# A change to a kernel

A Trainium2 kernel in raw Bass. Each change is traced through the code before it is run; then its result is given, and at the end why.

## The inputs

From the reference program:

~~~python
D_MODEL = 1024
BATCH = 1
SEQ = 512
DEPTH = 2
GRID_W = 64
CTX_LEN = 256
EPS = 1e-6
N_MOD = 6
HY_WIDTH = 512
HY_ORDER = 2
HY_BANDS = 16
HY_EMB = 1 + 2 * HY_BANDS
HY_FFN = 64
SHORT_K = 3
HY_FAST_DECAY = 0.3
HY_SLOW_DECAY = 1.5
HY_TARGET = 1e-2
MLA_HEADS = 8
QK_NOPE = 64
QK_ROPE = 32
V_DIM = 64
Q_LORA = 384
KV_LORA = 256
ROPE_PAIRS = QK_ROPE // 4
ROPE_BASE = 10000.0
ATTN_SCALE = (QK_NOPE + QK_ROPE) ** -0.5
Q_BLOCK = 128
N_GROUPS = 8
EXP_PER_GROUP = 8
N_EXPERTS = N_GROUPS * EXP_PER_GROUP
TOP_K = 2
D_EXPERT = 256
MOE_BLOCK = 128
HY_COLS = (HY_ORDER + 1) * HY_WIDTH
MLA_END = HY_COLS + Q_LORA + KV_LORA + QK_ROPE
IN_COLS = MLA_END + 2 * D_MODEL
kernel_name = "hyena_mla_hier_moe_dit_trunk"
~~~

The reference program's inputs, by name, type and shape:

~~~text
x: float32 [1, 512, 1024]
c: float32 [1, 1024]
ctx: float32 [1, 256, 1024]
c_ctx: float32 [1024]
w_ada: float32 [2, 1024, 6144]
b_ada: float32 [2, 6144]
norm1_g: float32 [2, 1024]
w_in: float32 [2, 1024, 4256]
q_norm_g: float32 [2, 384]
kv_norm_g: float32 [2, 256]
w_uq: float32 [2, 384, 768]
w_ukv: float32 [2, 256, 1024]
sc_w: float32 [2, 3, 1536]
sc_b: float32 [2, 1536]
flt_w1: float32 [2, 33, 64]
flt_b1: float32 [2, 64]
flt_freq: float32 [2, 64]
flt_w2: float32 [2, 64, 64]
flt_b2: float32 [2, 64]
flt_w3: float32 [2, 64, 2048]
flt_bias: float32 [2, 2, 512]
w_hy_o: float32 [2, 512, 1024]
w_mla_o: float32 [2, 512, 1024]
w_out: float32 [2, 1024, 1024]
norm2_g: float32 [2, 1024]
w_router_g: float32 [2, 1024, 8]
b_router_g: float32 [2, 8]
w_router_e: float32 [2, 1024, 64]
b_router_e: float32 [2, 64]
w_gate_e: float32 [2, 64, 1024, 256]
w_up_e: float32 [2, 64, 1024, 256]
w_down_e: float32 [2, 64, 256, 1024]
final_g: float32 [1024]
~~~

## The kernel

This version passes the check below. Parts that the changes do not touch are left out, as marked.

~~~python
import itertools
import math
from contextlib import ExitStack, contextmanager
import concourse.bass as bass
from concourse import mybir
import numpy as np
F32 = mybir.dt.float32
I32 = mybir.dt.int32
ACT = mybir.ActivationFunctionType
ALU = mybir.AluOpType
AX = mybir.AxisListType
P = 128
D = 1024
KC = D // P
SEQ, CTX = 512, 256
TOK = SEQ + CTX
# ... lines 17 to 27 left out
HEADS, NOPE, ROPE, VD = 8, 64, 32, 64
QK = NOPE + ROPE
QL, KVL = 384, 256
QC, KVC = QL // P, KVL // P
# ... lines 32 to 129 left out
    for _ in range(n):
# ... lines 131 to 145 left out
def prepare_stage(nc, m, a, consts, dram, rows_l, rows_g):
# ... lines 147 to 154 left out
    for _, _, t, _ in items:
# ... lines 156 to 168 left out
    place = {what: n for n, what in enumerate(shared)}
# ... lines 170 to 180 left out
    with stage(nc, "prep", sems, bufs) as (block, s):
# ... lines 182 to 185 left out
        def bank(n):
# ... lines 187 to 228 left out
        def _(pe):
# ... lines 230 to 238 left out
            def ada_columns(g):
                pe.wait_ge(s["rows_evac"], g + 1)
                for j in range(per):
                    last = nc.tensor.transpose(m.ps[:, g % 2, j * P:(j + 1) * P], s["rows"][:, g % 2, j * P:(j + 1) * P], m.ident[:])
                last.then_inc(s["cols_done"], 1)
            def bank_free(n):
                if n < 2:
                    return
                kind, k, g = shared[n - 2]
                if kind == "taps":
# ... lines 249 to 253 left out
            def taps(k):
                i, l, t, o = items[k]
                for g in range(NF):
# ... lines 257 to 260 left out
                    nc.tensor.matmul(m.ps[:, bank(n), 0:lengths[k]], s["w3"][of_layer(l), at:at + P],
                                     s["h"][of_layer(l), t * SEQ:t * SEQ + lengths[k]], start=True, stop=True).then_inc(s["h3_done"], 1)
            def turn(k):
                pe.wait_ge(s["taps_done"], k + 1)
                for g in range(2 * tiles[k]):
# ... lines 266 to 268 left out
                    for q in range(HC):
                        last = nc.tensor.transpose(m.ps[:, bank(n), q * P:(q + 1) * P], taps_of[:, k % 2, part, q, j * P:(j + 1) * P], m.ident[:])
                    last.then_inc(s["tr_done"], 1)
            def transform(k, j, is_sin):
# ... lines 273 to 282 left out
                if t == 0:
                    for second, terms in enumerate(TAPS_STEPS[j, is_sin]):
                        for x, (e, residue) in enumerate(terms):
# ... lines 286 to 294 left out
            nc.tensor.transpose(m.ps[:, 3, 0:RG_ALL], s["table"][0:RG_ALL, DEPTH], m.ident[0:RG_ALL, 0:RG_ALL]).then_inc(s["c_turned"], 1)
# ... lines 296 to 305 left out
            for l in range(DEPTH):
                last = nc.tensor.transpose(m.ps[:, 2, l * P:l * P + R_ALL], s["table"][0:R_ALL, l], m.ident[0:R_ALL, 0:R_ALL])
# ... lines 308 to 352 left out
        def _(act):
# ... lines 354 to 364 left out
            def backward(k):
                act.wait_ge(s["inverse_done"], k + 1)
                for q in range(HC):
                    b = taps_of[:, k % 2, 1, q, 0:lengths[k]]
                    nc.scalar.mul(b, b, rn[:, k % 2, HC + q:HC + q + 1]).then_inc(s["t_done"], 1)
            def turned_out(k):
# ... lines 371 to 373 left out
                for g in range(0, 2 * tiles[k], 2):
                    part, j = divmod(g, tiles[k])
                    act.wait_ge(s["tr_done"], turned[k] + g + 1)
                    nc.scalar.activation(f[:, part, j], m.ps[:, bank(place["turn", k, g])], ACT.Copy).then_inc(s["tr_evac_a"], 1)
            def other(k, j, part):
# ... lines 379 to 385 left out
                nc.scalar.activation(s["other"][:, part], m.ps[:, 6 + part], ACT.Copy).then_inc(s["other_done"], 1)
            def evacuate(g):
# ... lines 388 to 390 left out
                nc.scalar.activation(s["rows"][:, g % 2], m.ps[:, g % 2], ACT.Copy).then_inc(s["rows_evac"], 1)
# ... lines 392 to 401 left out
            act.dma_start(m.ident[:], consts["ident"]).then_inc(s["c_in"], 16)
# ... lines 403 to 411 left out
            for l in range(DEPTH):
                last = nc.scalar.activation(m.cols[:, l, 0:R_ALL], m.ps[:, 2, l * P:l * P + R_ALL], ACT.Copy)
# ... lines 414 to 458 left out
        def _(dve):
            link = Chain(dve, s["dve"])
            def decayed(k):
# ... lines 462 to 466 left out
                for g in range(NF):
                    e, q = divmod(g, HC)
                    dve.wait_ge(s["h3_done"], NF * k + g + 1)
                    nc.vector.tensor_tensor(taps_of[:, k % 2, e, q, 0:lengths[k]], m.ps[:, bank(place["taps", k, g]), 0:lengths[k]],
# ... lines 471 to 485 left out
            def split(k):
# ... lines 487 to 489 left out
                link(nc.vector.tensor_tensor(g[:, 0, :, 0], g[:, 0, :, 0], m.cols[:, l, col:col + HC], ALU.add))
                nc.vector.scalar_tensor_tensor(g[:, 1, :, 0:n], g[:, 1, :, 0:n], -2.0, g[:, 0, :, 0:n], ALU.mult, ALU.add).then_inc(s["taps_done"], 1)
            def turned_out(k):
# ... lines 493 to 495 left out
                for g in range(1, 2 * tiles[k], 2):
                    part, j = divmod(g, tiles[k])
                    dve.wait_ge(s["tr_done"], turned[k] + g + 1)
                    nc.vector.tensor_copy(f[:, part, j], m.ps[:, bank(place["turn", k, g])]).then_inc(s["tr_evac_v"], 1)
            def fold(k, j, part):
# ... lines 501 to 503 left out
                if items[k][2] == 0:
# ... lines 505 to 514 left out
                    kept, turned_sum = (even[:, 0], even[:, 1]), (m.ps[:, 4 + part], m.ps[:, 6 + part])
                    for p in range(2):
                        if part == 0:
                            nc.vector.tensor_tensor(out[:, p, p, 0], kept[p], turned_sum[p], ALU.add)
                            last = nc.vector.tensor_tensor(out[:, p, 1 - p, 0], kept[p], turned_sum[p], ALU.subtract)
                        else:
                            nc.vector.tensor_tensor(out[:, p, 0, 1], turned_sum[p], kept[p], ALU.add)
                            last = nc.vector.tensor_tensor(out[:, p, 1, 1], turned_sum[p], kept[p], ALU.subtract)
# ... lines 523 to 535 left out
            def biases(l):
                dve.wait_ge(s["mod_done"], (l + 1) * BLOCKS)
                for t in range(2):
                    last = nc.vector.tensor_tensor(m.mod[:, l, t], m.mod[:, l, t], m.cols[:, l, R_ADA:R_ADA + N_MOD * KC], ALU.add)
                link(last)
                for t in range(2):
                    for k, (part, row) in enumerate(((1, R_G1), (4, R_G2))):
                        nc.vector.scalar_tensor_tensor(m.gain[:, l, t, k], m.mod[:, l, t, part * KC:(part + 1) * KC],
                                                       1.0, m.cols[:, l, row:row + KC], ALU.add, ALU.mult)
# ... lines 545 to 607 left out
def first_norm_stage(nc, m, dram, prefetch):
# ... lines 609 to 611 left out
    with stage(nc, "norm1", sems, bufs) as (block, s):
        def evacuated(eng, past):
            eng.wait_ge(s["evac_a"], (past + 1) // 2)
            if past // 2:
                eng.wait_ge(s["evac_v"], past // 2)
# ... lines 617 to 627 left out
        def _(pe):
            for k, (t, at, n) in enumerate(streams):
# ... lines 630 to 640 left out
            for l in range(DEPTH):
                nc.tensor.transpose(m.ps[0:2 * N_MOD * KC, 0, l * P:(l + 1) * P], m.mod[:, l].rearrange("p t n -> p (t n)"), m.ident[:])
            nc.tensor.transpose(m.ps[0:4 * DEPTH * KC, 0, 2 * P:3 * P], m.gain.rearrange("p l t k c -> p (l t k c)"),
                                m.ident[:]).then_inc(s["mod_turned"], 1)
        @block.scalar
        def _(act):
            for k, (t, at, n) in enumerate(streams):
# ... lines 648 to 652 left out
            for k, n in ((0, 2 * N_MOD * KC), (1, 2 * N_MOD * KC), (2, 4 * DEPTH * KC)):
                last = nc.scalar.activation(s["mod"][0:n, k], m.ps[0:n, 0, k * P:(k + 1) * P], ACT.Copy)
            last.then_inc(s["mod_kept"], 1)
        @block.vector
        def _(dve):
            for j in range(TT):
                nc.vector.tensor_scalar_mul(s["diag"][:, j], m.ident[:], m.first_r[:, j:j + 1]).then_inc(s["diag_done"], 1)
            for k, (t, at, n) in enumerate(streams):
# ... lines 661 to 664 left out
BLEND_SIGNALS = ["g_in", *(f"y{j}_in" for j in range(TT)), "weights_spread", "sum_done", "gain_done", "added", "sq_done", "chain", "root_done", "scaled",
                 "tr_done", "evac_a", "evac_v", "out_done", "out_stored"]
ACT_CHUNKS = 4
def blend(nc, m, l, a, dram, s, homes, streams, out):
# ... lines 669 to 672 left out
    gated, scaled, sq = homes["gated"], homes["scaled"], homes["sq"]
# ... lines 674 to 687 left out
    def sync(sp):
        sp.wait_ge(s["late_done"], 1)
        for j, (t, tile) in enumerate(work):
# ... lines 691 to 698 left out
    def gpsimd(pool):
        for j, (t, tile) in enumerate(work):
            for k in range(2):
                nc.gpsimd.tensor_scalar(spread[:, j, k], m.ident[:], m.weight[:, k, tile:tile + 1], None, ALU.mult).then_inc(s["weights_spread"], 1)
    def residual(pe, j):
        for half in range(2):
            nc.tensor.matmul(m.ps[:, 2 * j + half], m.ident[:], m.resid[:, work[j][1], half * 512:(half + 1) * 512], start=True, stop=False)
# ... lines 706 to 710 left out
    def tensor(pe):
# ... lines 712 to 721 left out
        def turn(j):
            pe.wait_ge(s["scaled"], j + 1)
# ... lines 724 to 726 left out
            for c in range(KC):
                last = nc.tensor.transpose(m.ps[:, 4 + 2 * (j % 2) + c // 4, (c % 4) * P:(c % 4 + 1) * P], scaled[:, j % 2, c * P:(c + 1) * P], m.ident[:])
# ... lines 729 to 742 left out
    def scalar(act):
# ... lines 744 to 754 left out
        def scale(j):
# ... lines 756 to 758 left out
            nc.scalar.mul(scaled[:, j % 2], m.resid[:, work[j][1]], r[:, j:j + 1]).then_inc(s["scaled"], 1)
# ... lines 760 to 835 left out
def hyena_in_stage(nc, m, l, w_in, streams, early, then):
# ... lines 837 to 844 left out
    with stage(nc, f"hyin{l}", ["t1_done", "t2_done", "t3_done", "t4_done", "s1_done", "s2_done", "s3_done", "s4_done",
# ... lines 846 to 851 left out
        def col(row, i):
            return m.cols[:, l, row + i:row + i + 1]
# ... lines 854 to 859 left out
        def before(eng, name, n):
# ... lines 861 to 868 left out
        def _(pool):
            for i in range(NP):
                a11, a12, a21, a22 = weights(i)
                weights_in(pool, i)
                before(pool, "p5_done", i)
                nc.gpsimd.tensor_tensor(s1, a21, a22, ALU.add).then_inc(s["s1_done"], 1)
                pool.wait_ge(s["s1_done"], i + 1)
                before(pool, "p6_done", i)
                nc.gpsimd.tensor_tensor(s2, s1, a11, ALU.subtract).then_inc(s["s2_done"], 1)
                pool.wait_ge(s["s2_done"], i + 1)
                before(pool, "p3_done", i)
# ... lines 880 to 882 left out
        def _(pe):
            def product(bank, lhs, rhs):
                for k in range(KH):
                    ins = nc.tensor.matmul(m.ps[:, bank, 0:H], lhs[:, k], rhs[:, k], start=k == 0, stop=k == KH - 1)
                return ins
            def transposes(i):
# ... lines 889 to 891 left out
                for t, at, n in streams:
                    step = RESIDUES["xc"[t]]
                    by_residue = s["conv"][:, i % 2, at:at + n].rearrange("p (x r q) -> p q x r", r=P, q=step)
                    for j in range(n // P):
                        residue, x = divmod(j, n // P // step)
                        last = nc.tensor.transpose(m.ps[:, 4 + t, j * P:(j + 1) * P], by_residue[:, residue, x], m.ident[:])
                last.then_inc(s["tr_done"], 1)
            for i in range(NP):
# ... lines 900 to 902 left out
                before(pe, "u3_done", i)
                product(B1, a11, u11).then_inc(s["p1_done"], 1)
                before(pe, "c11_done", i)
                product(B2, a12, u21).then_inc(s["p2_done"], 1)
                pe.wait_ge(s["s4_done"], i + 1)
                before(pe, "c12_done", i)
# ... lines 909 to 911 left out
                before(pe, "u2_done", i)
# ... lines 913 to 917 left out
                before(pe, "u4_done", i)
                before(pe, "c22_done", i)
# ... lines 920 to 925 left out
                before(pe, "c21_done", i)
# ... lines 927 to 931 left out
        def _(act):
            def turned_out(k):
                act.wait_ge(s["tr_done"], k + 1)
                dst = m.v if k < HC else m.x1
                for half in range(2):
                    a, b = 4 * half, min(4 * half + 4, tiles)
                    if a < b:
                        ins = nc.scalar.activation(dst[:, a:b, (k % HC) * P:(k % HC + 1) * P],
                                                   m.ps[:, 4 + half, 0:(b - a) * P].rearrange("p (j c) -> p j c", c=P),
                                                   ACT.Copy)
# ... lines 942 to 949 left out
            for i in range(NP):
                act.wait_ge(s["p1_done"], i + 1)
                before(act, "c21_done", i)
                nc.scalar.activation(s["p1"][:], m.ps[:, B1, 0:H], ACT.Copy).then_inc(s["p1_kept"], 1)
# ... lines 954 to 1009 left out
            short_conv(NT - 1)
def conv_shape(name):
    n = (SEQ, CTX)[int(name[-1])]
    if name in ("dft0", "idft0"):
        return [P, 2 * XT, P]
    return [P, 2, n // P // 2, 2, HW] if name[0] == "h" else [P, 4, n // P // 2, n // 2]
def conv_load(sp, early, name, l, o, consts, dram):
    buf, loaded = early[name]
    kind, t = name[:-1], int(name[-1])
    src = dram["h"][l][t][o] if kind == "h" else (consts[f"{kind}_c"].rearrange("e (j p) k -> p e j k", p=P) if t else
                                                  consts[f"{kind}_x"].rearrange("e p k -> p e k"))
    sp.dma_start(buf[:], src).then_inc(loaded, 16)
LAT_KR, LAT_KV, LAT_COLS = QL, QL + ROPE, QL + ROPE + KVL
# ... lines 1023 to 1035 stand in the diff
    for i in range(n_jobs):
        if i >= 1:
            issued.append(("inverse", i - 1))
        issued += [("latent", n) for n in ahead[i]]
        if i + 1 < n_jobs:
            issued.append(("forward", i + 1))
        issued += [("latent", n) for n in behind[i]]
    issued.append(("inverse", n_jobs - 1))
    steps, pending = [], []
    for what, n in issued:
        steps.append((what, n))
        steps += [("turn", k) for k in pending]
        pending = [n] if what == "latent" else []
    return steps + [("turn", k) for k in pending]
def latent_loads(sp, l, w_in, latent, k):
    w, loaded = latent["w"], latent["in"]
    src = w_in[l].rearrange("(c p) n -> p c n", p=P)
    if k:
        sp.dma_start(w[:, :, LAT_KV:LAT_COLS], src[:, :, Q0 + QL:KR0]).then_inc(loaded[1], 16)
    else:
        sp.dma_start(w[:, :, 0:QL], src[:, :, Q0:Q0 + QL]).then_inc(loaded[0], 16)
        sp.dma_start(w[:, :, LAT_KR:LAT_KV], src[:, :, KR0:G0]).then_inc(loaded[0], 16)
def conv_stage(nc, m, l, streams, consts, dram, early, w_in, latent, then):
    HALF = HW // 2
# ... lines 1060 to 1062 left out
    order0 = {(t, half): i for i, (t, _, _, o, half) in enumerate(jobs) if o == 0}
    sems = ["dft1_in", "idft0_in", "idft1_in", "h1_in", "fwd_done", "other_done", "z_done", "z_joined", "products_done", "u_done", "sine_done", "dve", "y_done", "inv_done", "evac",
            "latent_done", "sums_done", "halves_set", "var_done", "r_done", "scaled", "turned", "kept", "blank"]
    late = [o == 1 and order0[t, half] == i - 2 for i, (t, _, _, o, half) in enumerate(jobs)]
    pooled = [i for i in range(NJ - 1) if not late[i + 1]]
    kinds, ahead, behind = latent_plan(l)
    steps, NU = latent_steps(ahead, behind), len(kinds)
    own = [name for t, _, _ in streams for name in (f"dft{t}", f"h{t}", f"idft{t}") if name not in early]
    bufs = [(name, conv_shape(name)) for name in own]
    chunks = XT // 2
    bufs += [("other", [P, chunks, 2 * HALF]), ("z", [P, 2, chunks, 2, HALF]), ("t", [P, 2, chunks, 2, HALF]),
             ("u", [P, 2, chunks, 2, HALF]), ("y", [P, 2, 2, chunks, 2, HALF]), ("g", [P, QC]), ("ss", [P, NU]), ("var", [P, NU]), ("r", [P, NU]), ("half", [P, 1])]
    with stage(nc, f"conv{l}", sems, bufs) as (block, s):
        data = {**early, **{name: (s[name], s[f"{name}_in"]) for name in own}}
        def lat(chunk, past):
            row, at = 2 + chunk // 2, SEQ + (chunk % 2) * P
            return m.yh[:, row, at:at + (past - chunk) * P]
# ... lines 1080 to 1086 stand in the diff
            for name in own:
                conv_load(sp, data, name, l, 0, consts, dram)
            latent_loads(sp, l, w_in, latent, 0)
            for t, _, _ in streams:
                sp.wait_ge(s["products_done"], order0[t, 1] + 1)
                sp.wait_ge(s["u_done"], order0[t, 1] + 1)
                conv_load(sp, data, f"h{t}", l, 1, consts, dram)
            sp.wait_ge(s["latent_done"], NU)
            then(sp)
        @block.tensor
        def _(pe):
            def forward(i):
                t, at, n, o, half = jobs[i]
                J, tok0, cols = n // P // 2, at // P, slice(half * HALF, (half + 1) * HALF)
# ... lines 1101 to 1107 left out
                if t == 0:
                    for e, residue in enumerate(FORWARD):
                        last = nc.tensor.matmul(m.ps[:, e // 2, (e % 2) * HALF:(e % 2 + 1) * HALF], dft[:, e], src[:, tok0 + residue, cols],
# ... lines 1111 to 1113 left out
                for j in range(J):
                    for e in range(4):
                        for x in range(J):
                            last = nc.tensor.matmul(m.ps[:, 2 * j + e // 2, (e % 2) * HALF:(e % 2 + 1) * HALF],
                                                    dft[:, e, x, j * P:(j + 1) * P],
                                                    src[:, tok0 + PARITY[e] * J + x, cols], start=x == 0, stop=x == J - 1)
                last.then_inc(s["fwd_done"], 1)
            def inverse(i):
# ... lines 1122 to 1129 left out
                if t == 0:
                    sums = y.rearrange("p s x c n -> p s (x c) n")
                    for q in range(1 if o == 0 else 2):
                        for residue in range(XT):
                            for fun, (sign, slot) in enumerate((COSINE_SUM[residue], SINE_SUM[residue])):
# ... lines 1135 to 1142 left out
                    return
                for q in range(2 * J if o == 0 else 2):
                    for parity in (range(2) if o else (q // J,)):
                        parts = ((0, 0), (1, 3)) if parity == 0 else ((0, 2), (1, 1))
                        k = 0
                        for part, e in parts:
                            for x in range(J):
                                if o == 0:
                                    out, lhs, rhs = (m.ps[:, b + q // 2, (q % 2) * HALF:(q % 2 + 1) * HALF],
                                                     mat[:, e, x, (q % J) * P:(q % J + 1) * P], y[:, parity, x, part])
                                else:
                                    out, lhs, rhs = (m.ps[:, b + q, parity * n // 2:(parity + 1) * n // 2],
                                                     y[:, parity, x, part, q * P:(q + 1) * P], mat[:, e, x])
                                last = nc.tensor.matmul(out, lhs, rhs, start=k == 0, stop=k == 2 * J - 1)
# ... lines 1157 to 1180 stand in the diff
                run[what](n)
# ... lines 1182 to 1191 stand in the diff
                if n >= 1:
# ... lines 1193 to 1215 stand in the diff
                act.wait_ge(s["fwd_done"], i + 1)
                if i >= 1:
                    act.wait_ge(s["z_done"], i)
                nc.scalar.activation(s["other"][:, 0:J], m.ps[:, 1:2 * J:2], ACT.Copy).then_inc(s["other_done"], 1)
            nc.scalar.mul(s["g"][:], m.cols[:, l, R_QG:R_QG + QC], SCALE)
            run = {"forward": other, "latent": normalised, "turn": keep}
            for what, n in steps:
                if what in run:
                    run[what](n)
        @block.gpsimd
        def _(pool):
            def roots(n):
                if n == 0:
                    pool.wait_ge(s["halves_set"], 1)
# ... lines 1230 to 1239 left out
            nc.gpsimd.memset(lat(3, 4)[:, 0:NOPE], 0.0).then_inc(s["blank"], 1)
            for i in range(NJ):
                for n in ahead[i]:
# ... lines 1243 to 1245 left out
                for n in behind[i]:
                    roots(n)
        @block.vector
        def _(dve):
            link = Chain(dve, s["dve"])
            def unfold(i):
                t, at, n, o, half = jobs[i]
                J = n // P // 2
# ... lines 1254 to 1266 left out
            def products(i):
                t, at, n, o, half = jobs[i]
                J = n // P // 2
# ... lines 1270 to 1288 left out
            def sums(i):
                t, at, n, o, half = jobs[i]
                J = n // P // 2
# ... lines 1292 to 1345 left out
def attention_loads(eng, l, i, a, early):
    wq, wk, loaded = early
    wq_src = a["w_uq"][l].rearrange("(c p) (h k) -> p c h k", p=P, k=QK)
    wk_src = a["w_ukv"][l].rearrange("(c p) (h k) -> p c h k", p=P, k=NOPE + VD)
    def run(h):
        eng.dma_start(wq[:, h, :, 0:QK], wq_src[:, :, i * 2 + h]).then_inc(loaded[h], 16)
        eng.dma_start(wk[:, h], wk_src[:, :, i * 2 + h, 0:NOPE]).then_inc(loaded[h], 16)
    return run
def attention_stage(nc, m, l, a, streams_q, early, values_w, rope_in, then):
# ... lines 1355 to 1360 left out
        for at, k0, nk in ((0, 0, TOK), (GQ, 0, TOK)) + (((SEQ, SEQ, CTX),) if ctx_q else ()):
# ... lines 1362 to 1367 left out
    kinds = ("qx0", "qx1", "kx", "kc") + (("qc",) if ctx_q else ())
    NK = len(kinds)
# ... lines 1370 to 1377 left out
    with stage(nc, f"attn{l}", ["swapped", "key_copied", "v_done", "v_evac", "proj_done", "rot_done", "proj_act", "rotated",
# ... lines 1379 to 1388 left out
        def with_group_end(u):
            return [g for g, (*_, past) in enumerate(groups) if past == u]
# ... lines 1391 to 1398 left out
        def _(pool):
            def swaps(i):
                for h in range(2):
                    pool.wait_ge(loaded[h], i * 32 + 32)
                    raw = wq[:, h, :, NOPE:QK].rearrange("p c (a h k) -> p c a h k", a=2, h=2)
                    swap = wq[:, h, :, QK:P].rearrange("p c (a h k) -> p c a h k", a=2, h=2)
                    for b in range(2):
                        for a in range(2):
                            nc.gpsimd.tensor_copy(swap[:, :, a, b], raw[:, :, a, 1 - b]).then_inc(s["swapped"], 1)
# ... lines 1408 to 1411 left out
            nc.gpsimd.memset(m.key[NOPE:QK, :, 0:SEQ], 0.0).then_inc(s["key_zeroed"], 1)
# ... lines 1413 to 1418 left out
            nc.gpsimd.tensor_copy(s["key"][NOPE:P, :, 0:SEQ], m.key[NOPE:P, :, 0:SEQ]).then_inc(s["key_copied"], 1)
            pool.wait_ge(s["key_copied"], 1)
            nc.gpsimd.tensor_copy(s["key"][NOPE:QK, :, SEQ:TOK], m.key[NOPE:QK, :, SEQ:TOK]).then_inc(s["key_copied"], 1)
# ... lines 1422 to 1434 left out
        def _(pe):
            def project(i, k):
                n = NK * i + k
                kind = kinds[k]
# ... lines 1439 to 1444 left out
                if kind[:2] == "qx":
                    h = k
                    for c in range(QC):
                        last = nc.tensor.matmul(m.ps[:, 7], wq[:, h, c], m.qn[:, c, 0:SEQ], start=c == 0, stop=c == QC - 1)
                elif kind == "qc":
                    for h in range(2):
                        for c in range(QC):
                            last = nc.tensor.matmul(m.ps[:, 7, h * CTX:(h + 1) * CTX], wq[:, h, c], m.qn[:, c, SEQ:TOK], start=c == 0, stop=c == QC - 1)
                else:
                    at, n_k = (0, SEQ) if kind == "kx" else (SEQ, CTX)
                    for c in range(KVC):
                        for h in range(2):
                            last = nc.tensor.matmul(m.ps[h * NOPE:(h + 1) * NOPE, 7, 0:n_k], wk[:, h, c], m.kvn[:, c, at:at + n_k],
# ... lines 1458 to 1478 left out
            def transposes(u):
# ... lines 1480 to 1487 left out
                for k in range(nk // P):
                    kb = k if k < na else k - na
                    last = nc.tensor.transpose(m.ps[:, 4 if k < na else 5, kb * P:(kb + 1) * P], s["p"][:, u % 4, k * P:(k + 1) * P], m.ident[:])
                last.then_inc(s["tr_done"], 1)
            def values(g):
                i, at, k0, nk, past = groups[g]
                pe.wait_ge(s["ta_done"], past)
                pe.wait_ge(s["tv_done"], past)
# ... lines 1496 to 1502 left out
            def token_values(j):
# ... lines 1504 to 1507 left out
                for c in range(KVC):
                    last = nc.tensor.matmul(m.ps[:, 4 + j % 2], m.kvn[:, c, j * P:(j + 1) * P], wv[:, c], start=c == 0, stop=c == KVC - 1)
# ... lines 1510 to 1525 left out
        def _(act):
            def keep(i, k):
                kind = kinds[k]
                act.wait_ge(s["proj_done"], NK * i + k + 1)
                par = i % 2
                if kind[:2] == "qx":
                    act.wait_ge(s["rot_done"], 2 * i + k + 1)
                    nc.scalar.activation(s["q"][0:QK, par, k, 0:SEQ], m.ps[0:QK, 7], ACT.Copy).then_inc(s["proj_act"], 1)
                elif kind == "qc":
                    for h in range(2):
                        last = nc.scalar.activation(s["q"][0:QK, par, h, SEQ:TOK], m.ps[0:QK, 7, h * CTX:(h + 1) * CTX], ACT.Copy)
                    last.then_inc(s["proj_act"], 1)
                else:
                    at, n_k = (0, SEQ) if kind == "kx" else (SEQ, CTX)
                    for h in range(2):
                        last = nc.scalar.activation(keys[par][0:NOPE, h, at:at + n_k], m.ps[h * NOPE:(h + 1) * NOPE, 7, 0:n_k], ACT.Copy)
# ... lines 1542 to 1549 left out
            def copy_transposed(u):
# ... lines 1551 to 1555 left out
                nc.scalar.activation(s["pt"][:, g % 2, h, 0:n, q * P:(q + 1) * P], m.ps[:, 4, 0:n * P].rearrange("p (k q) -> p k q", q=P),
                                     ACT.Copy).then_inc(s["ta_done"], 1)
# ... lines 1558 to 1567 left out
        def _(dve):
            def rotate(i, k):
# ... lines 1570 to 1574 left out
                nc.vector.tensor_tensor(s["t"][QK:P, k, 0], m.ps[NOPE:QK, 7], m.rope[NOPE:QK], ALU.mult)
# ... lines 1576 to 1597 left out
            def output(g):
                i, at, k0, nk, past = groups[g]
                dve.wait_ge(s["pv_done"], g + 1)
                nc.vector.tensor_copy(m.ya[:, i, at:at + GQ], m.ps[:, 6, 0:GQ]).then_inc(s["o_done"], 1)
            def rotary_key(j):
                t = s["t"][NOPE:QK, 0]
                if j == 0:
                    dve.wait_ge(rope_in, 16)
                    nc.vector.tensor_tensor(t[:, 0], m.kr[NOPE:QK, 0:SEQ], m.rope[NOPE:QK], ALU.mult)
                    nc.vector.tensor_tensor(t[:, 1], m.kr[QK:P, 0:SEQ], m.rope[QK:P], ALU.mult).then_inc(s["turned"], 1)
# ... lines 1608 to 1610 left out
                elif j == 3:
                    for h in range(2):
                        nc.vector.tensor_copy(m.key[NOPE:QK, h, SEQ:TOK], m.kr[NOPE:QK, SEQ:TOK]).then_inc(s["key_made"], 1)
# ... lines 1614 to 1634 left out
    for at, n, src, col in ((0, KC, a["w_in"], G0), (KC, KC, a["w_in"], G0 + D), (2 * KC, HC, a["w_hy_o"], 0),
                            (2 * KC + HC, HC, a["w_mla_o"], 0)):
        eng.dma_start(w[:, b, at:at + n], src[l].rearrange("(c p) n -> p c n", p=P)[:, :, bass.ds(i * (2 * P) + (b * P + col), P)]
                      ).then_inc(loaded[b], 16)
def merge_stage(nc, m, l, a, streams, early, token_sums, then):
# ... lines 1640 to 1645 left out
    with stage(nc, f"merge{l}", ["t1_done", "t2_done", "t3_done", "t4_done", "s1_done", "s2_done", "s3_done", "s4_done",
# ... lines 1647 to 1686 left out
        def _(pe):
            def product(bank, lhs, rhs):
                for k in range(KH):
                    ins = nc.tensor.matmul(m.ps[:, bank, 0:H], lhs[:, k], rhs[:, k], start=k == 0, stop=k == KH - 1)
# ... lines 1691 to 1738 left out
        def _(act):
            def sigmoid(out, in_):
                nc.scalar.activation(out, in_, ACT.Sigmoid).then_inc(s["sig_done"], 1)
            for c in range(KC):
# ... lines 1743 to 1747 left out
                nc.scalar.activation(s["p1"][:, b], m.ps[:, X, 0:H], ACT.Copy).then_inc(s["p1_kept"], 1)
                act.wait_ge(s["p5_done"], c + 1)
                nc.scalar.activation(s["p5"][:, b], m.ps[:, Z, 0:H], ACT.Copy).then_inc(s["p5_kept"], 1)
# ... lines 1751 to 1801 left out
def out_stage(nc, m, l, dram, streams, early, picks, first_rows, gathered, router_loads, then, freed):
# ... lines 1803 to 1805 left out
    HALF = D // 2
# ... lines 1807 to 1810 left out
    with stage(nc, f"out{l}", ["gates_in", "rows_in", "mm_done", "prod_done", "added", "sq_done", "var_done", "root_done", "r_done", "gained", "utok_done", "u_out", "zeroed", "rows_kept",
                               "spread", "const_done", "const_kept", "gains_kept", "tr_done", "ut_done", "lg_done", "lg_evac", "both_done", "total_done", "rank_done",
                               "slots_done", "listed", "soft_ready", "exps", "weighed", "dve"],
               [("gap", [P, 8]), ("ut", [P, KC, P]), ("g", [P, NS, 3, D]), ("t", [P, HALF]), ("sq", [P, HALF]), ("utok", [P, D]),
# ... lines 1815 to 1817 left out
                ("big", [P, 2, NE]), ("both", [P, NE]), ("before", [P, 2, NE]), ("slot", [P, 2, SLOTS]), ("tag", [P, 2, NE]),
# ... lines 1819 to 1822 left out
        def cols(half):
            return slice(half * HALF, (half + 1) * HALF)
# ... lines 1825 to 1837 left out
        def _(pe):
# ... lines 1839 to 1861 left out
            def turn(j, half):
# ... lines 1863 to 1866 left out
                for c in range(KC // 2):
                    at = half * HALF + c * P
                    last = nc.tensor.transpose(m.ps[:, 4 + half, c * P:(c + 1) * P], m.resid[:, tile, at:at + P], m.ident[:])
# ... lines 1870 to 1878 left out
            def rank(j):
# ... lines 1880 to 1882 left out
                nc.tensor.matmul(m.ps[:, 2 * (j % 2) + 1, 0:NE], m.ones[:], s["before"][:, j % 2], start=True, stop=False)
                nc.tensor.matmul(m.ps[:, 2 * (j % 2) + 1, 0:NE], triu[:], s["both"][:], start=False, stop=True).then_inc(s["rank_done"], 1)
# ... lines 1885 to 1915 left out
            nc.tensor.matmul(m.ps[:, 5, 0:NE], m.ones[:], s["before"][:, NT % 2], start=True, stop=True).then_inc(s["rank_done"], 1)
# ... lines 1917 to 1920 left out
        def _(act):
            def square(j, half):
# ... lines 1923 to 1925 left out
                nc.scalar.activation(s["sq"][:], m.resid[:, work[j][1], cols(half)], ACT.Square, scale=1.0 / 32,
                                     accum_out=s["ss"][:, j, half:half + 1]).then_inc(s["sq_done"], 1)
            def turned_out(j, half):
# ... lines 1929 to 1933 left out
                nc.scalar.activation(s["ut"][:, half * KC // 2:(half + 1) * KC // 2], m.ps[:, 4 + half].rearrange("p (c q) -> p c q", q=P),
                                     ACT.Copy).then_inc(s["ut_done"], 1)
# ... lines 1936 to 1977 left out
        def _(dve):
# ... lines 1979 to 1983 left out
            def gate(j, half):
# ... lines 1985 to 1989 left out
                nc.vector.tensor_tensor(s["t"][:], m.ps[:, 2 * (j % 2) + half], s["g"][:, t, 0, cols(half)], ALU.mult).then_inc(s["prod_done"], 1)
                dve.wait_ge(s["prod_done"], done + 1)
                nc.vector.tensor_tensor(m.resid[:, tile, cols(half)], m.resid[:, tile, cols(half)], s["t"][:], ALU.add).then_inc(s["added"], 1)
# ... lines 1993 to 1999 left out
            def gained(j, half):
# ... lines 2001 to 2007 left out
                nc.vector.tensor_tensor(s["utok"][:, cols(half)], m.resid[:, tile, cols(half)], s["g"][:, t, 1, cols(half)], ALU.mult).then_inc(s["gained"], 1)
# ... lines 2009 to 2027 left out
            def selection(j):
# ... lines 2029 to 2042 left out
                nc.vector.tensor_tensor(s["both"][:], sel[:, 0, j], sel[:, 1, j], ALU.add).then_inc(s["both_done"], 1)
                dve.wait_ge(s["both_done"], j + 1)
                link_total = nc.vector.tensor_tensor(s["before"][:, (j + 1) % 2], s["before"][:, j % 2], s["both"][:], ALU.add)
# ... lines 2046 to 2085 left out
            by_turn = s["before"][:, 0].rearrange("p (e k) -> p k e", k=2)
# ... lines 2087 to 2122 left out
def chip_memory(nc, ctx):
    def sb(name, shape, dtype=F32):
        return ctx.enter_context(nc.sbuf_tensor(name, shape, dtype))
# ... lines 2126 to 2128 left out
    m.ident = sb("ident", [P, P])
    m.ones = sb("ones", [P, P])
    m.cols = sb("cols", [P, DEPTH, R_ALL])
# ... lines 2132 to 2139 left out
    m.ps = ctx.enter_context(nc.psum_tensor("ps", [P, 8, 512], F32))
    return m
def mixers(nc, m, l, a, consts, dram, late, begun):
    last = l == DEPTH - 1
    streams = spans(not last)
    def buffer(scope, name, shape):
        return scope.enter_context(nc.sbuf_tensor(f"{name}{l}", shape, F32))
    def signals(name, n):
        return [nc.alloc_semaphore(f"{name}{l}_{k}") for k in range(n)]
    with ExitStack() as whole, ExitStack() as until_merge, ExitStack() as until_qkv, ExitStack() as until_conv:
# ... lines 2150 to 2161 left out
        with ExitStack() as part:
# ... lines 2163 to 2171 left out
            m.kvn = until_merge.enter_context(nc.sbuf_tensor(f"kvn{l}", [P, KVC, TOK], F32, side="right"))
            heads_top = nc.sbuf_top
            latent = {"w": until_qkv.enter_context(nc.sbuf_tensor(f"w_qkv{l}", [P, KC, LAT_COLS], F32, side="right")), "in": signals("w_qkv_in", 2)}
# ... lines 2175 to 2195 left out
        with ExitStack() as part:
            part.enter_context(nc.sbuf_tensor(f"heads_home{l}", [P, (heads_top - at) // 4], F32, side="right"))
# ... lines 2198 to 2254 left out
        last = nc.tensor.transpose(ps[:, c * SLOTS:(c + 1) * SLOTS], src.rearrange("p (q c) -> p c q", c=n)[:, c], ident[0:SLOTS, 0:SLOTS])
# ... lines 2256 to 2264 left out
def moe_stage(nc, m, l, a, dram, ring, homes, streams, picks, first_loads, first_rows, out):
# ... lines 2266 to 2279 left out
    at = -(-nc.sbuf_base // 32) * 32
    for _, shape in below:
# ... lines 2282 to 2287 left out
    with stage(nc, f"moe{l}", sems, bufs) as (block, s):
# ... lines 2289 to 2365 left out
        def _(pe):
            def x_transposes(j, b, r):
# ... lines 2368 to 2370 left out
                strided_transposes(nc, m.ps[:, 2 + b % 2], xg[b % GR], KC, m.ident).then_inc(s["xt_done"], 1)
# ... lines 2372 to 2377 left out
            def body(j, b, r):
# ... lines 2379 to 2389 left out
                strided_transposes(nc, m.ps[:, 4], h[:, b % 2], 2, m.ident).then_inc(s["ht_done"], 1)
# ... lines 2391 to 2439 left out
        def _(dve):
# ... lines 2441 to 2483 left out
                link(nc.vector.scalar_tensor_tensor(s["at"][:], s["q"][:], -float(SLOTS), pos[:, :, 0:NT], ALU.mult, ALU.add))
# ... lines 2485 to 2503 left out
            def behind(b):
# ... lines 2505 to 2517 left out
def late_experts(nc, m, l, a, dram, s, ring, first_xg, n_tok, gated_rows):
# ... lines 2519 to 2557 left out
    def tensor(pe):
        def body(i):
            pe.wait_ge(s["late_g_in"], i * 16 + 16)
            pe.sem_inc(s["turns"], 1)
            strided_transposes(nc, m.ps[:, 0], xg, KC, m.ident).then_inc(s["late_pe"], 1)
# ... lines 2563 to 2567 left out
            strided_transposes(nc, m.ps[:, 2], h, 2, m.ident).then_inc(s["late_pe"], 1)
# ... lines 2569 to 2599 left out
def blend_homes(nc, l, slot_at, base, top, final):
# ... lines 2601 to 2612 left out
    else:
        homes["u"], homes["w_hy"] = at("next_u", [P, KC, TOK], base), at("next_w_hy", [P, 2, KC, HW], top - 2 * KC * HW * 4)
        homes["w_hy_in"] = [nc.alloc_semaphore(f"w_hy_in{l + 1}_{k}") for k in range(2)]
# ... lines 2616 to 2702 left out
~~~

## The check

Each version is built for the chip and then run in the instruction-level simulator with its race detector on. The run must end, and the outputs must be finite and agree with the reference within bounds. A version can fail by a data race, a semaphore race, a deadlock, NaN or inf, wrong values, a read of memory that it has not written, or a refusal by the build. The simulator fills memory that was never written with NaN and refuses most reads of bytes that still belong to an earlier tile. The race detector takes semaphore waits and drains, with what follows from them, as order. Queue order serves between TensorE's matmuls and transposes, except in the row-tile case below; on another engine it does not order a compute instruction's write after an earlier compute instruction's read, whatever the distance. It also counts as data races, when nothing orders them, two engines on one PSUM bank and 32-partition quadrant, reads included; two matmuls from different row tiles of one tiling mode into one bank and quadrant; and two Pool instructions in which different Q7 cores both read or both write the same 16 partitions, the cores being counted from each operand's start partition. A wait on an engine's compute instruction covers its earlier compute instructions. Most reads of SBUF or PSUM bytes last written under another tensor's name are refused, padding included.

## Change 1, to the kernel above

~~~diff
--- before.py
+++ after.py
@@ -1023,13 +1023,19 @@
 def latent_plan(l):
     if l < DEPTH - 1:
         kinds = [("kv", 0), ("kv", 1), ("kv", 2), ("kv", 3), ("kv", 4), ("kv", 5), ("q", 0), ("q", 1), ("q", 2), ("q", 3), ("q", 4), ("q", 5)]
-        ahead = [(), (), (), (), (), (), (), ()]
-        behind = [(0, 1, 2), (3, 4, 5), (), (6,), (7, 8), (9,), (10,), (11,)]
+        ahead = [(0,), (), (), (), (), (), (), ()]
+        behind = [(1, 2), (3, 4), (5, 6), (7,), (8,), (9,), (10,), (11,)]
     else:
         kinds = [("kv", 0), ("kv", 1), ("kv", 2), ("kv", 3), ("kc", 4), ("kc", 5), ("q", 0), ("q", 1), ("q", 2), ("q", 3)]
-        ahead = [(), (4,), (6,), ()]
-        behind = [(0, 1, 2, 3), (5,), (7,), (8, 9)]
+        ahead = [(0,), (4,), (6,), ()]
+        behind = [(1, 2, 3), (5,), (7,), (8, 9)]
     return kinds, ahead, behind
+def latent_room(kinds, n):
+    return (6 + n % 4 // 2, n % 2 * 2 * P, 2 * P) if kinds[n][0] == "kv" else (6 + n % 2, 0, 4 * P)
+def latent_room_free(kinds, n):
+    bank, at, size = latent_room(kinds, n)
+    before = [latent_room(kinds, k) for k in range(n)]
+    return max((k + 1 for k, (b, start, length) in enumerate(before) if b == bank and start < at + size and at < start + length), default=0)
 def latent_steps(ahead, behind):
     n_jobs = len(behind)
     issued = [("forward", 0)]
@@ -1080,7 +1086,8 @@
         def latent_of(n):
             kind, j = kinds[n]
             kv_at = 0 if kind == "kv" else ROPE
-            return kind, j, slice(j * P, (j + 1) * P), 6 + n % 2, kv_at
+            bank, at, size = latent_room(kinds, n)
+            return kind, j, slice(j * P, (j + 1) * P), m.ps[:, bank, at:at + size], kv_at
         @block.sync
         def _(sp):
             latent_loads(sp, l, w_in, latent, 1)
@@ -1157,24 +1164,24 @@
                                 k += 1
                 last.then_inc(s["inv_done"], 1)
             def latents(n):
-                kind, j, cols, bank, _ = latent_of(n)
+                kind, j, cols, room, _ = latent_of(n)
                 if kind != "kv":
                     pe.wait_ge(latent["in"][0], 32)
                 if kind != "q":
                     pe.wait_ge(latent["in"][1], 16)
-                if n >= 2:
-                    pe.wait_ge(s["kept"], n - 1)
+                if latent_room_free(kinds, n):
+                    pe.wait_ge(s["kept"], latent_room_free(kinds, n))
                 at, past = {"q": (0, LAT_KV), "kv": (LAT_KV, LAT_COLS), "kc": (LAT_KR, LAT_COLS)}[kind]
                 for c in range(KC):
-                    last = nc.tensor.matmul(m.ps[:, bank, 0:past - at], m.u[:, c, cols], latent["w"][:, c, at:past], start=c == 0, stop=c == KC - 1)
+                    last = nc.tensor.matmul(room[:, 0:past - at], m.u[:, c, cols], latent["w"][:, c, at:past], start=c == 0, stop=c == KC - 1)
                 last.then_inc(s["latent_done"], 1)
             def turn(n):
-                kind, j, cols, bank, _ = latent_of(n)
+                kind, j, cols, room, _ = latent_of(n)
                 pe.wait_ge(s["scaled"], n + 1)
                 if kind != "kv":
                     pe.wait_ge(s["blank"], 1)
                 for c in {"q": (0, 1, 2, 3), "kv": (0, 1), "kc": (0, 1, 3)}[kind]:
-                    last = nc.tensor.transpose(m.ps[:, bank, c * P:(c + 1) * P], lat(c, c + 1), m.ident[:])
+                    last = nc.tensor.transpose(room[:, c * P:(c + 1) * P], lat(c, c + 1), m.ident[:])
                 last.then_inc(s["turned"], 1)
             run = {"forward": forward, "inverse": inverse, "latent": latents, "turn": turn}
             for what, n in steps:
@@ -1182,10 +1189,10 @@
         @block.scalar
         def _(act):
             def normalised(n):
-                kind, j, cols, bank, kv_at = latent_of(n)
+                kind, j, cols, room, kv_at = latent_of(n)
                 act.wait_ge(s["latent_done"], n + 1)
-                raw, dump, size = ((m.ps[:, bank, 0:QL], m.qn[:, :, cols], QL) if kind == "q" else
-                                   (m.ps[:, bank, kv_at:kv_at + KVL], m.kvn[:, :, cols], KVL))
+                raw, dump, size = ((room[:, 0:QL], m.qn[:, :, cols], QL) if kind == "q" else
+                                   (room[:, kv_at:kv_at + KVL], m.kvn[:, :, cols], KVL))
                 nc.scalar.activation(dump, raw.rearrange("p (c q) -> p c q", q=P), ACT.Square, scale=size ** -0.5,
                                      accum_out=s["ss"][:, n:n + 1]).then_inc(s["sums_done"], 1)
                 act.wait_ge(s["r_done"], n + 1)
@@ -1193,23 +1200,23 @@
                     act.wait_ge(s["turned"], n)
                 r = s["r"][:, n:n + 1]
                 if kind == "q":
-                    nc.scalar.mul(lat(2, 3), m.ps[:, bank, 2 * P:3 * P], r)
+                    nc.scalar.mul(lat(2, 3), room[:, 2 * P:3 * P], r)
                     kv_at = 0
                 if kind != "kv":
-                    raw = m.ps[:, bank, 0:ROPE] if kind == "kc" else m.ps[:, bank, LAT_KR:LAT_KV]
+                    raw = room[:, 0:ROPE] if kind == "kc" else room[:, LAT_KR:LAT_KV]
                     nc.scalar.activation(lat(3, 4)[:, NOPE:QK], raw, ACT.Copy)
                     raw, swap = (x.rearrange("p (a h k) -> p a h k", a=2, h=2) for x in (raw, lat(3, 4)[:, QK:P]))
                     for h in range(2):
                         nc.scalar.activation(swap[:, :, 1 - h], raw[:, :, h], ACT.Copy)
-                nc.scalar.mul(lat(0, 2), m.ps[:, bank, kv_at:kv_at + 2 * P], r).then_inc(s["scaled"], 1)
+                nc.scalar.mul(lat(0, 2), room[:, kv_at:kv_at + 2 * P], r).then_inc(s["scaled"], 1)
             def keep(n):
-                kind, j, cols, bank, _ = latent_of(n)
+                kind, j, cols, room, _ = latent_of(n)
                 act.wait_ge(s["turned"], n + 1)
                 for c in range(QC if kind == "q" else KVC):
                     out, g = (m.qn[:, c, cols], s["g"][:, c:c + 1]) if kind == "q" else (m.kvn[:, c, cols], m.cols[:, l, R_KVG + c:R_KVG + c + 1])
-                    last = nc.scalar.mul(out, m.ps[:, bank, c * P:(c + 1) * P], g)
+                    last = nc.scalar.mul(out, room[:, c * P:(c + 1) * P], g)
                 if kind != "kv":
-                    last = nc.scalar.activation(m.kr[NOPE:P, cols], m.ps[NOPE:P, bank, 3 * P:4 * P], ACT.Copy)
+                    last = nc.scalar.activation(m.kr[NOPE:P, cols], room[NOPE:P, 3 * P:4 * P], ACT.Copy)
                 last.then_inc(s["kept"], 1)
             def other(i):
                 J = jobs[i][2] // P // 2
~~~

### Trace

1. The diff, hunk by hunk.
 - `latent_plan`: latent 0 moves to `ahead[0]` in both layers. In layer 0 `behind` becomes `[(1, 2), (3, 4), (5, 6), (7,), (8,), (9,), (10,), (11,)]`; in the last layer `behind[0]` becomes `(1, 2, 3)`.
 - New `latent_room`: a kv unit gets a 256-column half of PSUM bank 6 or 7, and a q or kc unit a whole bank. New `latent_room_free`: the highest earlier unit whose columns overlap, plus one.
 - `latent_of`: returns a view of `m.ps` in place of a bank number.
 - `latents`, `turn`: write through `room`. The wait `kept >= n - 1` for n >= 2 becomes `kept >= latent_room_free(kinds, n)`, and is dropped where that is 0.
 - `normalised`, `keep`: read through `room`.

2. Rooms for layer 0, by hand. `6 + n % 4 // 2` parses as 6 + ((n % 4) // 2).
 - Units 0 and 1: bank 6, columns 0-255 and 256-511.
 - Units 2 and 3: bank 7, the same two halves.
 - Units 4 and 5: bank 6 again, the two halves.
 - Units 6 to 11 (q): bank 6 for even n, bank 7 for odd n, 512 columns.
 
 The views stay inside one 2 KiB bank. kv needs LAT_COLS - LAT_KV = 256 columns, kc 288, q 416, and the turned kr chunk ends at 512. All fit. For kv, `kv_at` is 0, so `room[:, 0:256]` is exact. The operands are legal.

3. Wait values from `latent_room_free`.
 - n=0 to 3: no overlapping column, so 0 and no wait.
 - n=4: overlaps unit 0, so 1. n=5: overlaps unit 1, so 2.
 - n=6 (bank 6, whole): units 0, 1, 4 and 5 overlap, so 6.
 - n=7 (bank 7, whole): units 2 and 3, so 4.
 - n=8: the latest overlap is unit 6, so 7. n=9: unit 7, so 8.

4. Step list for layer 0. `issued` begins forward 0, latent 0, forward 1, latent 1, latent 2, inverse 0, forward 2, latent 3, latent 4, inverse 1, forward 3, latent 5, latent 6, inverse 2. Each step is followed by the pending turn. That gives, on PE: forward 0, latents 0, forward 1, turn 0, latents 1, latents 2, turn 1, inverse 0, turn 2, forward 2, latents 3, latents 4, turn 3, inverse 1, turn 4, forward 3, latents 5, latents 6, turn 5. On ACT: other 0, normalised 0, other 1, keep 0, normalised 1, normalised 2, keep 1, and so on.

5. Does the first latent start with its data? `latents(0)` waits `latent["in"][1] >= 16`, and `latent_loads(sp, l, w_in, latent, 1)` is the first DMA of the sync block. The q weights are needed only from n=6 and their wait of 32 stands. The `roots` order on Pool and the first lines of the DVE side are left out, so they are not judged. The start of this unit closes on that wait.

6. Does `start=True` of unit 1 hurt unit 0, now that both share bank 6? The Trainium skill's PSUM page says a first matmul clears written-bits over the whole bank and quadrants written, not the data. Unit 0's eight matmuls are finished on PE by then, since matmuls complete in program order, and turn 0's outputs are complete transposes that nothing adds to. No open group is broken, and the values survive.

7. Is bank 6 free of other engines when `latents(1)` writes it? On PE, turn 0 ends with `last.then_inc(s["turned"], 1)`, giving turned = 1. Next comes `latents(1)`. Its waits are `latent["in"][1] >= 16`, already met, and `if latent_room_free(kinds, n):`, which is false for n=1. So PE proceeds at once into bank 6, columns 256-511, partitions 0-127.
 
 On ACT, `keep(0)` runs after `act.wait_ge(s["turned"], 1)` and reads `room[:, c * P:(c + 1) * P]` for c = 0, 1: bank 6, columns 0-255, partitions 0-127. Same bank, all four quadrants, TensorE writing against ScalarE reading.

8. Does something else order them? For keep(0) before latents(1), PE would need a wait on `kept`; it has none until n=4. The waits of forward(1) come before turn 0 and so before keep 0 can start. For latents(1) before keep(0), ACT would need `latent_done >= 2`; its first such wait is in normalised(1), after keep(0). Nothing orders the pair either way. The Trainium skill's PSUM page states that different columns of one bank and quadrant still collide between two engines. The old code put unit 1 in bank 7, so this access pair is new. Behind turn 0 neither side waits for the other, so they may overlap in time too. This is a PSUM bank conflict, open with no closing line.

9. Further of the same kind: on bank 7, keep(2) needs turned = 3 from turn 2, while `latents(3)` has no `kept` wait. Forward 2 lies between them, with some waits left out, so this one is less certain. In the last layer, keep(0) against latents(1) repeats exactly: latent 0, forward 1, turn 0, latent 1.

10. Can the whole-bank wait of unit 6 be met? `latents(6)` waits `kept >= 6`. The sixth increment is keep(5)'s, behind `act.wait_ge(s["turned"], 6)`. That increment is turn 5's, which follows latents 6 on PE's queue. PE waits for ACT and ACT for PE: a cycle, on every schedule that gets there. The old value n - 1 = 5 asked only for keep(4).

11. Last layer for the same question: n=4 asks kept 2, n=5 asks 4, n=6 (units 0, 1 and 4 in bank 6) asks 5. Step order there is latent 5, inverse 1, turn 5, latent 6, so no cycle arises. n=9 (bank 7, unit 7) asks 8; latents 8 and turn 7 precede it, and the wait is met.

12. Ranking. Two faults stand: the unordered bank 6 pair at unit 1, and the wait cycle at unit 6, both in layer 0. The bank pair is met far earlier, in the first job of the stage, and lacks order on every schedule; the cycle comes only in the third job. The printed lines give no sign that raw semaphore cycles are found before the run. The forecast is a data race on PSUM bank 6 between `latents(1)` and `keep(0)`, with the deadlock behind it as the alternative.

Verdict before the run: it fails with a data race (chance of passing: 2 in 100).

### Result

The version failed with a data race.

~~~text
PsumBankConflict: PSUM bank conflict (core 0): Activation READ(ps) and the earlier PE WRITE(ps) both use PSUM bank 6, partitions 0-31, and nothing orders them: the earlier instruction is PE instruction #880 and engine Activation is only synchronized with PE instructions through #872.
Prior Instruction I-2738 :  PE Matmult out=[dt.float32@ps_set+3328:[[4096, 128], [1, 256]]] in=[dt.float32@w_qkv0_set+5120:[[5376, 128], [1, 256]], dt.float32@u0_set+5504:[[6144, 128], [1, 128]]] start_tensor_calc=False stop_tensor_calc=True tile_size=(128, 128) tile_position=(0, 0)  update:S[conv0_latent_done]++1
Current Instruction I-3044 : ACT Activation wait:S[conv0_turned]>=1 out=[dt.float32@kvn0_set:[[1536, 128], [1, 128]]] in=[dt.float32@ps_set+3072:[[4096, 128], [1, 128]], 0, dt.float32@cols_set+67:[[250, 128], [1, 1]], 0] func=ActivationFunctionType.Identity 
~~~

## Trying a fix

Steps 7 and 8 found this pair: PE #880, at ps+3328, is the last of the eight matmuls of `latents(1)`; the read at ps+3072 is c = 0 of `keep(0)`, covered only through #872. Consecutive units need different banks, reuse needs bank-wide `kept`; step 10's cycle closes too.

~~~diff
--- before.py
+++ after.py
@@ -1032,9 +1032,9 @@
     return kinds, ahead, behind
 def latent_room(kinds, n):
-    return (6 + n % 4 // 2, n % 2 * 2 * P, 2 * P) if kinds[n][0] == "kv" else (6 + n % 2, 0, 4 * P)
+    return (6 + n % 2, n % 4 // 2 * 2 * P, 2 * P) if kinds[n][0] == "kv" else (6 + n % 2, 0, 4 * P)
 def latent_room_free(kinds, n):
     bank, at, size = latent_room(kinds, n)
     before = [latent_room(kinds, k) for k in range(n)]
-    return max((k + 1 for k, (b, start, length) in enumerate(before) if b == bank and start < at + size and at < start + length), default=0)
+    return max((k + 1 for k, (b, start, length) in enumerate(before) if b == bank), default=0)
 def latent_steps(ahead, behind):
     n_jobs = len(behind)
~~~

The wait becomes `kept >= n - 1` from n = 2, and neighbouring units alternate between banks 6 and 7, so PE never writes a bank that ACT still reads. Turn n - 2 always precedes latents n on PE, so unit 6 asks for 5 and no cycle forms. The half-bank rooms and the earlier unit 0 stay. The remaining risk is the left-out order of `roots(0)`, `halves_set` and the Vector work, which the move of unit 0 into `ahead[0]` exercises; it is likely sound. Chance of passing: 83 in 100.

The patched version passed the check.

The pass confirms that both edits together close the race and that the run ends; neither edit was run alone, and the patched version was not run on a chip. The patch cures the fault. It keeps the new schedule and the early latent 0, but gives up the packing: `kept >= n - 1` is again the wait, so both halves of one bank are never in use at once. The column offsets remain without effect on order.

## Why change 1 failed

The deciding rule, in the message and on the Trainium skill's PSUM page, is bank and 32-partition quadrant, not columns. Before the change, `6 + n % 2` put neighbouring units in different banks, and `pe.wait_ge(s["kept"], n - 1)` guarded each bank's reuse. A chip could go wrong too where the two overlap in time: the page measures a collision error, disjoint columns included, and mostly wrong data for a colliding reader.

The trace in hindsight. Steps 7 and 8 decided it: no `kept` wait on `latents(1)`, and no earlier ACT wait for `latent_done >= 2`. The result confirms the bank 6 pair. Step 9's bank 7 pair rested partly on left-out lines of forward 2, and the run stopped before it.

Step 10's cycle recounts: `latents(6)` asks `kept` 6, whose sixth increment needs turn 5, queued behind it. No run reached it, since the race came first. The patched version does not have it: it asks 5, given by `keep(4)`, whose turn 4 is queued earlier.

To carry over. When a change packs two units into one PSUM bank by columns, check every other engine's reads and writes of either unit against TensorE's writes to the other, by bank and 32-partition quadrant. A wait computed from column overlap does not order such a pair, so something else must.
